# A change to a kernel

A Trainium2 kernel in Tile. Each change is traced through the code before it is run; then its result is given, and at the end why.

## The inputs

From the reference program:

~~~python
D_MODEL = 1024
BATCH = 1
SEQ = 512
DEPTH = 1
CHUNK = 64
N_META = 16
Q_BLOCK = 128
HEAD_DIM = 64
ROPE_DIM = HEAD_DIM // 4
ROPE_THETA = 500000.0
SB_HEADS = 8
DSA_HEADS = 8
KV_LATENT = 128
NOPE_DIM = HEAD_DIM - ROPE_DIM
IDX_HEADS = 8
IDX_DIM = 64
TOPK_MAX = 256
N_GROUPS = 4
EXP_PER_GROUP = 8
N_EXPERTS = N_GROUPS * EXP_PER_GROUP
TOP_E = 2
D_EXPERT = 512
EXPERT_BLOCK = 128
NORM_EPS = 1e-6
SB_W = SB_HEADS * HEAD_DIM
DSA_W = DSA_HEADS * HEAD_DIM
SPLITS = (SB_W, SB_W, SB_W, DSA_W, KV_LATENT, ROPE_DIM, IDX_HEADS * IDX_DIM, IDX_DIM, IDX_HEADS, D_MODEL, D_MODEL)
IN_WIDTH = 3 * SB_W + DSA_W + KV_LATENT + ROPE_DIM + IDX_HEADS * IDX_DIM + IDX_DIM + IDX_HEADS + 2 * D_MODEL
kernel_name = "hybrid_sb_dsa_hmoe_meta"
_drawn_inputs = setup_inputs
def setup_inputs(seed: int = 0) -> dict:
    key = jax.random.key(seed)
    ks = jax.random.split(key, 20)
    f32 = jnp.float32
    nrm = lambda k, shape, s: jax.random.normal(k, shape, f32) * s
    return {
        "x": nrm(ks[0], (BATCH, SEQ, D_MODEL), 1.0),
        "meta_tokens": nrm(ks[1], (N_META, D_MODEL), 1.0),
        "norm_mix_g": 1.0 + nrm(ks[2], (DEPTH, D_MODEL), 0.02),
        "w_in": nrm(ks[3], (DEPTH, D_MODEL, IN_WIDTH), D_MODEL ** -0.5),
        "w_uk": nrm(ks[4], (DEPTH, DSA_HEADS, KV_LATENT, NOPE_DIM), KV_LATENT ** -0.5),
        "w_uv": nrm(ks[5], (DEPTH, DSA_HEADS, KV_LATENT, HEAD_DIM), KV_LATENT ** -0.5),
        "w_up_a": nrm(ks[6], (DEPTH, SB_W, D_MODEL), SB_W ** -0.5),
        "w_up_b": nrm(ks[7], (DEPTH, DSA_W, D_MODEL), DSA_W ** -0.5),
        "w_o": nrm(ks[8], (DEPTH, D_MODEL, D_MODEL), D_MODEL ** -0.5),
        "norm_ffn_g": 1.0 + nrm(ks[9], (DEPTH, D_MODEL), 0.02),
        "w_group": nrm(ks[10], (DEPTH, D_MODEL, N_GROUPS), D_MODEL ** -0.5),
        "b_group": nrm(ks[11], (DEPTH, N_GROUPS), 0.01),
        "w_router": nrm(ks[12], (DEPTH, D_MODEL, N_EXPERTS), D_MODEL ** -0.5),
        "b_router": nrm(ks[13], (DEPTH, N_EXPERTS), 0.01),
        "w1": nrm(ks[14], (DEPTH, N_EXPERTS, D_MODEL, D_EXPERT), D_MODEL ** -0.5),
        "w3": nrm(ks[15], (DEPTH, N_EXPERTS, D_MODEL, D_EXPERT), D_MODEL ** -0.5),
        "w2": nrm(ks[16], (DEPTH, N_EXPERTS, D_EXPERT, D_MODEL), D_EXPERT ** -0.5),
        "norm_final_g": 1.0 + nrm(ks[17], (D_MODEL,), 0.02),
    }
def setup_inputs(seed=0):
    import zlib
    import numpy as np
    out = dict(_drawn_inputs(seed))
    spreads = {}
    factors = {'b_group': 3.206, 'b_router': 3.251, 'norm_final_g': 2.873}
    for name, (base, spread) in spreads.items():
        noise = np.random.default_rng([zlib.crc32(name.encode()), seed]).standard_normal(out[name].shape)
        drawn = base * np.exp(spread * noise) if base else spread * noise
        out[name] = __import__('jax').numpy.asarray(drawn.astype(out[name].dtype))
    for name, factor in factors.items():
        out[name] = (out[name] * factor).astype(out[name].dtype)
    return out
~~~

## The kernel

This version passes the check below. Parts that the changes do not touch are left out, as marked.

~~~python
from contextlib import ExitStack
import numpy as np
import concourse.bass as bass
import concourse.tile as tile
from concourse import mybir
from concourse._compat import with_exitstack
F32 = mybir.dt.float32
F32R = mybir.dt.float32r
F16 = mybir.dt.float16
BF16 = mybir.dt.bfloat16
I32 = mybir.dt.int32
U32 = mybir.dt.uint32
# ... lines 13 to 15 left out
D = 1024
T = 512
# ... lines 18 to 24 stand in the diff
EPS = 1e-6
NEG = -1e30
SLOT = 4224
CAP = 64
MAX_OV = 16
O_QA, O_KA, O_VA, O_QB, O_CKV, O_QI, O_KI, O_GA, O_GB = 0, 512, 1024, 1536, 2048, 2192, 2704, 2776, 3800
# ... lines 31 to 57 left out
def halves(n):
    return [(0, n)] if n <= 512 else [(0, n // 2), (n // 2, n)]
class Body:
    def __init__(self, ctx, tc, aps):
# ... lines 62 to 65 left out
        self.big = ent(tc.tile_pool(name="big", bufs=1))
        self.sm = ent(tc.tile_pool(name="sm", bufs=2))
        self.ps = ent(tc.tile_pool(name="ps", bufs=1, space=bass.MemoryType.PSUM))
        self.dr = ent(tc.tile_pool(name="dr", bufs=1, space=bass.MemoryType.DRAM))
# ... lines 70 to 74 left out
    def nm(self, s):
        self.n += 1
        return f"{s}{self.n}"
    def R(self, shape, dt=F32, s="r"):
# ... lines 79 to 87 stand in the diff
        return self.ps.tile([128, 512], F32, name=self.nm("tr"), tag="tr", bufs=2)
    def av(self):
        return self.ps.tile([128, 512], F32, name=self.nm("av"), tag="av", bufs=1)
    def S(self, shape, dt=F32, s="s", bufs=2, tag=None):
        return self.sm.tile(shape, dt, name=self.nm(s), tag=tag or s, bufs=bufs)
    def C(self, shape, dt=F32, s="c"):
        return self.cp.tile(shape, dt, name=self.nm(s), tag=self.nm(s), bufs=1)
    def queue(self, shape, *pieces):
        self.loads.append((shape, pieces))
# ... lines 97 to 104 left out
    def take(self):
        self.run_ahead(max(self.ahead, 1))
        t = self.issued[self.taken]
        self.issued[self.taken] = None
# ... lines 109 to 122 stand in the diff
            self.nc.scalar.activation(hi, src, AF.Copy)
            self.nc.vector.tensor_tensor(lo, src, hi.bitcast(F32), ALU.subtract)
        else:
            self.nc.scalar.activation(hi, src, AF.Copy, scale=scale)
            self.nc.vector.scalar_tensor_tensor(lo, src, scale, hi.bitcast(F32), op0=ALU.mult, op1=ALU.subtract)
    def setup(self):
# ... lines 129 to 137 left out
        self.srope = self.C([128, 128], F32R, "srope")
# ... lines 139 to 141 left out
        self.gat = [self.dr.tile([128, 8, 512], F32, name=f"gate{i}", tag=f"gate{i}") for i in range(2)]
        self.u2d = self.dr.tile([T, D], F32, name="u2d", tag="u2d")
        self.y2d = self.dr.tile([2 * T, D], F32, name="y2d", tag="y2d")
        win = a["w_in"].rearrange("(c p) n -> p c n", p=128)
        def unit(*cols):
            for kh in range(2):
                pc, at = [], 0
                for c0, n in cols:
                    pc.append((lambda t, at=at, n=n: t[:, :, at:at + n],
# ... lines 151 to 177 stand in the diff
                for kp in range(2):
                    self.queue([128, 2, 512], (lambda t: t, v[:, 2 * kp:2 * kp + 2, 512 * nh:512 * nh + 512]))
        v = a["w_o"].rearrange("(c p) n -> p c n", p=128)
        for nh in range(2):
# ... lines 182 to 190 left out
    def expert_pieces(self, w1, w3, w2):
# ... lines 192 to 197 left out
        for g in range(4):
            r.append(([128, 1, 1024], v[:, g:g + 1, :]))
# ... lines 200 to 206 stand in the diff
        nc.vector.tensor_scalar(ms[:rows], ss[:rows], 1.0 / D, EPS, op0=ALU.mult, op1=ALU.add)
# ... lines 208 to 210 left out
    def stage_u(self):
        nc, a = self.nc, self.a
# ... lines 213 to 226 stand in the diff
            x, rows = (xs[b], 128) if b < NB else (xm, NM)
# ... lines 228 to 230 left out
            if b < NB:
                for q in range(2):
# ... lines 233 to 235 left out
                    for i in range(2):
                        c0 = NM + 128 * b
                        self.pair_split(self.uH[2 * q + i][:, :, c0:c0 + 128], self.uL[2 * q + i][:, :, c0:c0 + 128],
                                        p[:, 256 * i:256 * i + 256].rearrange("p (c n) -> p c n", c=2))
            else:
                p = self.tr()
                for i in range(8):
                    nc.tensor.transpose(p[:, 16 * i:16 * i + 16], xn[:NM, 128 * i:128 * i + 128], self.idt[:NM, :NM])
# ... lines 244 to 251 stand in the diff
                nc.vector.tensor_copy(um[:, 2 * i:2 * i + 2].rearrange("p c (r m) -> p c r m", r=4)[:, :, :, 0:NM],
                                      u[i][:, :, 0:NM].bitcast(F32).unsqueeze(2).to_broadcast([128, 2, 4, NM]))
    def ust(self, c, b):
        if b < NB:
            cols = slice(NM + 128 * b, NM + 128 * b + 128)
            return self.uH[c // 2][:, c % 2, cols], self.uL[c // 2][:, c % 2, cols]
        return self.umH[:, c, :], self.umL[:, c, :]
    def proj_nat(self, blocks, n, evac):
        nc = self.nc
        w = [self.split(self.take(), n if n < 256 else None) for _ in range(2)]
        for i, b in enumerate(blocks):
# ... lines 263 to 265 left out
            for c in range(8):
                hi, lo = w[c // 4]
                sh, sl = self.ust(c, b)
# ... lines 269 to 292 stand in the diff
        v = [i[:, :n].rearrange(f"p ({' '.join(names)}) -> p {' '.join(names)}", **kw) for i in t]
        nc.gpsimd.tensor_tensor(v[0], x1, cos, ALU.mult)
        nc.gpsimd.tensor_tensor(v[1], x2, sin, ALU.mult)
# ... lines 296 to 299 left out
    def cossin(self, b0, nb):
        r = []
        for c in (C_COS, C_SIN):
            r.append(self.cs[:, c + 8 * b0:c + 8 * (b0 + nb)].rearrange("p (b f) -> p b f", b=nb))
# ... lines 304 to 318 stand in the diff
            kr, ki = c[:, :, 128:144], c[:, :, 144:208]
# ... lines 320 to 327 left out
        self.kr = self.R([128, NK], F32R, "kr")
        self.kiHL = self.R([128, 2, NK], F32R, "kiHL")
        self.ckv = self.R([128, 2, NK], F32R, "ckv")
        self.ckm = self.C([128, 2, 128], F32R, "ckm")
        for j in range(3):
# ... lines 333 to 338 left out
            for q, c0, n in ((p, NM, T), (pm, 0, NM)):
# ... lines 340 to 342 left out
                else:
                    t = self.kiHL if j == 1 else self.ckv
                    self.pair_split(t[:, 0, c0:c0 + n], t[:, 1, c0:c0 + n], q[:, :n])
            if j == 2:
# ... lines 347 to 353 stand in the diff
        for i in range(2):
            for bb in range(2):
                x = t[i][:, bb].rearrange("p (h f) -> p h f", h=8)
                cos, sin = self.cossin(2 * i + bb, 1)
                self.rope(x[:, :, 0:8], x[:, :, 8:16], x[:, :, 0:8], x[:, :, 8:16],
                          cos.to_broadcast([128, 8, 8]), sin.to_broadcast([128, 8, 8]), [128, 8, 8])
        return t
    def q_pair_from_nat(self, t, g, scale):
        p = self.tr()
        for b in range(4):
# ... lines 364 to 370 stand in the diff
            nc.scalar.activation(q[s, i], p[s], AF.Copy, scale=scale)
            nc.vector.scalar_tensor_tensor(q[d, i], p[s], scale, q[s, i].bitcast(F32), op0=ALU.mult, op1=ALU.subtract)
        return q
    def logits(self, q, i, j, hl, diag=False):
        nc = self.nc
        r = []
        nk = NM + 128 * (j + 1)
        for x0, x1 in halves(nk):
            p = self.mm()
            st = q[:, i, 128 * j:128 * j + 128]
            d = diag and x1 == nk
            nc.tensor.matmul(p[:, :x1 - x0], st, hl[:, 0, x0:x1], start=True, stop=False)
            nc.tensor.matmul(p[:, :x1 - x0], st, hl[:, 1, x0:x1], start=False, stop=not d)
            if d:
                nc.tensor.matmul(p[:, x1 - x0 - 128:x1 - x0], self.idb, self.maskb, start=False, stop=True)
            r.append((x0, x1, p[:, :x1 - x0]))
        return r
    OFF = [0, 144, 416, 816]
    def stage_scores(self):
        nc = self.nc
        self.sc = self.C([128, 1344], F32, "score")
        nat = self.nat_q()
        for g in range(4):
            q = self.q_pair_from_nat(nat, g, 1.0)
            for i in range(2):
# ... lines 396 to 402 stand in the diff
                        if h == 0:
                            nc.vector.tensor_scalar(o, r[:, :x1 - x0], w, 0.0, op0=ALU.mult, op1=ALU.add)
                        else:
                            nc.vector.scalar_tensor_tensor(o, r[:, :x1 - x0], w, o, op0=ALU.mult, op1=ALU.add)
        for j in range(4):
            o = self.OFF[j] + NM + 128 * j + 64
# ... lines 409 to 421 stand in the diff
        vm = self.R([128, 8, 128], F32R, "VM")
        self.nc.gpsimd.memset(vm.bitcast(F32), 0.0)
        return v, vm
    def v_put(self, v, vm, b, p, h0, nh):
# ... lines 426 to 428 left out
        else:
            for par in range(2):
                rows = slice(64 * par, 64 * par + 64)
                t = vm[rows, h0:h0 + nh, :].rearrange("p (g r) f -> p g r f", r=2)[:, :, par, :]
                s = src[rows].rearrange("p (g r) f -> p g r f", r=2)[:, :, par, :]
# ... lines 434 to 440 stand in the diff
                                  a[j][:, :, 0:NM].unsqueeze(2).to_broadcast([128, 2, 2, NM]))
# ... lines 442 to 452 stand in the diff
            nc.tensor.matmul(o, vm[:, h, :], mt, start=True, stop=False)
            for kt in range(4):
                n = 128 * (4 - kt)
                p = self.tr()
# ... lines 457 to 549 stand in the diff
        for b in range(5):
            p = self.mm()
# ... lines 552 to 554 left out
                s = [self.ckm[:, k, :] for k in range(2)]
# ... lines 556 to 637 stand in the diff
        for b in range(NB):
# ... lines 639 to 645 stand in the diff
        nc.scalar.dma_start(wr[:, :, 4:36], a["w_router"].rearrange("(p c) n -> p c n", p=128))
        br = self.C([128, 36], F32, "br")
        nc.scalar.dma_start(br[:, 0:4], a["b_group"].partition_broadcast(128))
        nc.scalar.dma_start(br[:, 4:36], a["b_router"].partition_broadcast(128))
        self.g2, self.wr, self.br = g2, wr, br
        for nh in range(2):
# ... lines 652 to 663 left out
    def route(self, b):
        nc, cs = self.nc, self.cs
        if b == 0:
# ... lines 667 to 671 left out
            nc.gpsimd.memset(self.onesb, 1.0)
# ... lines 673 to 683 stand in the diff
            for i in range(4):
                nc.tensor.transpose(p[:, 128 * i:128 * i + 128], uv[:, 4 * q + i, :], self.idt)
            (nc.scalar.copy if q else nc.vector.tensor_copy)(ut[q].rearrange("p c n -> p (c n)"), p)
# ... lines 687 to 693 stand in the diff
        lg = self.S([128, 36], F32, "lg")
        nc.vector.tensor_tensor(lg, lq[:, 0:36], self.br, ALU.add)
# ... lines 696 to 715 left out
        gi = softmax_top(lg[:, 0:4], 4, g8)
# ... lines 717 to 727 left out
        gt = self.S([128, 2], F32, "gt")
# ... lines 729 to 742 left out
    def slots(self):
        nc, cs = self.nc, self.cs
        cnt = self.av()[:, 0:32]
# ... lines 746 to 763 stand in the diff
        look(cs[:, C_PAR:C_PAR + 32], par)
        look(cs[:, C_COL:C_COL + 32], col)
# ... lines 766 to 796 left out
        nc.vector.tensor_tensor(self.tok, tp[:, 32:64], emp, ALU.add)
        self.dst = self.C([128, 32], I32, "dst")
# ... lines 799 to 806 stand in the diff
        nc.vector.tensor_tensor(o2, io, en[0:1].unsqueeze(1).to_broadcast(sh), ALU.is_lt)
        nc.vector.tensor_tensor(o1, o1, o2, ALU.mult)
# ... lines 809 to 811 left out
        nc.vector.tensor_reduce(oe, o1, axis=AX.X, op=ALU.add)
# ... lines 813 to 821 left out
    def x_pair(self, x):
        nc = self.nc
        xv = x.rearrange("t (p c) -> t c p", c=8)
        xs = []
        for q in range(2):
# ... lines 827 to 833 stand in the diff
            xs.append(t)
        return xs
    def up(self, xs, par, get):
        nc = self.nc
        p = self.mm()
        for g in range(4):
            hi, lo = self.split(get())
            for c in range(2):
# ... lines 842 to 855 stand in the diff
    def down(self, hid, get, ytile, yrows):
# ... lines 857 to 867 left out
        nc.scalar.activation(ytile[yrows, 0:512], o[0][0:64], AF.Copy)
# ... lines 869 to 875 stand in the diff
        for e in range(NE + 1):
            pr, par = divmod(e, 2)
            if e == 0:
# ... lines 879 to 885 stand in the diff
                g1 = self.up(xs[pr], par, self.take)
# ... lines 887 to 896 left out
        with self.tc.For_i(0, n, 1) as i:
# ... lines 898 to 903 left out
            xs = self.x_pair(x)
            w = [a[k][bass.ds(e, 1)].rearrange("o r f -> (o r) f") for k in ("w1", "w3", "w2")]
            pieces = iter(self.expert_pieces(*w))
            def get():
                shape, src = next(pieces)
# ... lines 909 to 922 stand in the diff
            h = self.h[b]
            for k in range(2):
                y = self.R([128, D], F32, "yin")
# ... lines 926 to 932 stand in the diff
def block_kernel(ctx: ExitStack, tc: tile.TileContext, **aps):
    s = Body(ctx, tc, aps)
    s.setup()
# ... lines 936 to 944 stand in the diff
    s.ahead = 20
# ... lines 946 to 971 left out
~~~

## The check

Each version is built for the chip and then run in the instruction-level simulator with its race detector on. The run must end, and the outputs must be finite and agree with the reference within bounds. A version can fail by a data race, a semaphore race, a deadlock, NaN or inf, wrong values, a read of memory that it has not written, or a refusal by the build. The simulator fills memory that was never written with NaN and refuses most reads of bytes that still belong to an earlier tile. Tile gives a tile its slot at its first write; tiles of one tag take their slots in the order in which the code first writes them, while other ready work may be reordered; a deadlock over slots is found when the kernel is built.

## Change 1, to the kernel above

~~~diff
--- before.py
+++ after.py
@@ -18,7 +18,7 @@
 NM = 16
 NK = T + NM
 NB = 4
-NH = 8
+NHEAD = 8
 HD = 64
 NE = 32
 DE = 512
@@ -79,9 +79,13 @@
         return self.big.tile(shape, dt, name=self.nm(s), tag="R", bufs=self.NR)
     def W(self, shape, dt=F32R, s="w"):
         return self.big.tile(shape, dt, name=self.nm(s), tag="W", bufs=self.NW)
-    def Tt(self, shape, dt=F32, s="t"):
-        return self.big.tile(shape, dt, name=self.nm(s), tag="T", bufs=self.NT)
-    NR, NW, NT = 26, 8, 10
+    def P(self, shape, dt=F32, s="p"):
+        return self.big.tile(shape, dt, name=self.nm(s), tag="P", bufs=self.NP)
+    def A(self, shape, dt=F32, s="a"):
+        return self.big.tile(shape, dt, name=self.nm(s), tag="A", bufs=self.NA)
+    def H(self, shape, dt=F32, s="h"):
+        return self.big.tile(shape, dt, name=self.nm(s), tag="H", bufs=self.NH)
+    NR, NW, NP, NA, NH = 27, 8, 4, 4, 6
     def mm(self):
         return self.ps.tile([128, 512], F32, name=self.nm("mm"), tag="mm", bufs=5)
     def tr(self):
@@ -109,14 +113,14 @@
         self.taken += 1
         self.run_ahead()
         return t
-    def split(self, raw, n=None):
+    def split(self, raw, n=None, eng=None):
         shape = [128] + list(raw.shape[1:])
         hi, lo = self.W(shape), self.W(shape)
         r, h, l = raw, hi, lo
         if n is not None:
             r, h, l = raw[:, :, :n], hi[:, :, :n], lo[:, :, :n]
         self.nc.scalar.activation(h, r, AF.Copy)
-        self.nc.vector.tensor_tensor(l, r, h.bitcast(F32), ALU.subtract)
+        (eng or self.nc.vector).tensor_tensor(l, r, h.bitcast(F32), ALU.subtract)
         return hi, lo
     def pair_split(self, hi, lo, src, scale=None):
         if scale is None:
@@ -151,27 +155,26 @@
                                win[:, 4 * kh:4 * kh + 4, c0:c0 + n]))
                     at += n
                 self.queue([128, 4, 256], *pc)
+        def unit128(c0):
+            self.queue([128, 8, 128], (lambda t: t, win[:, :, c0:c0 + 128]))
         unit((O_CKV, 144), (O_KI, 72))
         unit((O_QI, 256))
         unit((O_QI + 256, 256))
         unit((O_VA, 256))
         unit((O_VA + 256, 256))
-        gates = [O_GA + 256 * i for i in range(4)] + [O_GB + 256 * i for i in range(4)]
-        self.gate_units = 0
-        order = []
-        for g2 in range(2):
-            order += [("a", g2), ("g",), ("g",)]
-        order += [("b", 0), ("b", 1), ("g",), ("g",), ("g",), ("g",)]
-        gi = 0
-        for o in order:
-            if o[0] == "a":
-                unit((O_QA + 256 * o[1], 256))
-                unit((O_KA + 256 * o[1], 256))
-            elif o[0] == "b":
-                unit((O_QB + 256 * o[1], 256))
+        self.gate_n = 0
+        for g in range(4):
+            if g == 0:
+                unit128(O_QA)
+                unit128(O_KA)
+            if g < 3:
+                unit128(O_QA + 128 * (g + 1))
+                unit128(O_KA + 128 * (g + 1))
             else:
-                unit((gates[gi], 256))
-                gi += 1
+                unit((O_QB, 256))
+                unit((O_QB + 256, 256))
+            for i in range(4 * g, 4 * g + 4):
+                unit128((O_GA if i < 8 else O_GB) + 128 * (i % 8))
         for w in ("w_up_a", "w_up_b"):
             v = a[w].rearrange("(c p) n -> p c n", p=128)
             for nh in range(2):
@@ -200,7 +203,7 @@
         return r
     def rstd(self, x, rows=128):
         nc = self.nc
-        junk = self.Tt([128, D], F32, "junk")
+        junk = self.A([128, D], F32, "junk")
         ss = self.S([128, 1], F32, "ss")
         nc.scalar.activation(junk[:rows], x, AF.Square, accum_out=ss[:rows])
         ms = self.S([128, 1], F32, "ms")
@@ -213,14 +216,14 @@
         self.uH = [self.R([128, 2, NK], F32R, "uH") for _ in range(4)]
         self.uL = [self.R([128, 2, NK], F32R, "uL") for _ in range(4)]
         xs = []
-        xm = self.Tt([128, D], F32, "xm")
+        xm = self.P([128, D], F32, "xm")
         nc.scalar.dma_start(xm[:NM], a["meta_tokens"])
         for b in range(NB):
-            t = self.Tt([128, D], F32, "x")
+            t = self.A([128, D], F32, "x")
             nc.sync.dma_start(t, a["x"][128 * b:128 * b + 128])
             xs.append(t)
             if b == 0:
-                gb = self.Tt([128, D], F32, "gmix")
+                gb = self.P([128, D], F32, "gmix")
                 nc.scalar.dma_start(gb, a["norm_mix_g"].partition_broadcast(128))
             self.run_ahead(1 if b == 1 else 0)
         for b in range(NB + 1):
@@ -244,8 +247,8 @@
                 for i in range(4):
                     self.pair_split(self.uH[i][:, :, 0:NM], self.uL[i][:, :, 0:NM],
                                     p[:, 32 * i:32 * i + 32].rearrange("p (c n) -> p c n", c=2))
-        self.umH = self.Tt([128, 8, 128], F32R, "umH")
-        self.umL = self.Tt([128, 8, 128], F32R, "umL")
+        self.umH = self.R([128, 8, 128], F32R, "umH")
+        self.umL = self.R([128, 8, 128], F32R, "umL")
         for um, u in ((self.umH, self.uH), (self.umL, self.uL)):
             nc.vector.memset(um.bitcast(F32), 0.0)
             for i in range(4):
@@ -269,24 +272,20 @@
                 for k, (s, m) in enumerate(((sh, hi), (sh, lo), (sl, hi))):
                     nc.tensor.matmul(o, s, m[:, c % 4, :n], start=(c == 0 and k == 0), stop=(c == 7 and k == 2))
             evac(b, o)
-    def proj_t(self, evac, keys=False):
-        nc = self.nc
-        w = [self.split(self.take()) for _ in range(2)]
-        cols = [(0, 264), (264, 528)] if keys else [(NM, NK)]
-        for j in range(2):
-            for x0, x1 in cols:
-                p = self.mm()
-                for c in range(8):
-                    hi, lo = w[c // 4]
-                    wh = hi[:, c % 4, 128 * j:128 * j + 128]
-                    wl = lo[:, c % 4, 128 * j:128 * j + 128]
-                    uh, ul = self.uH[c // 2][:, c % 2, x0:x1], self.uL[c // 2][:, c % 2, x0:x1]
-                    for k, (s, m) in enumerate(((wh, uh), (wh, ul), (wl, uh))):
-                        nc.tensor.matmul(p[:, :x1 - x0], s, m, start=(c == 0 and k == 0), stop=(c == 7 and k == 2))
-                evac(j, x0, x1, p[:, :x1 - x0])
+    def proj_t(self, evac, keys=False, eng=None):
+        nc = self.nc
+        hi, lo = self.split(self.take(), eng=eng)
+        for x0, x1 in [(0, 264), (264, 528)] if keys else [(NM, NK)]:
+            p = self.mm()
+            for c in range(8):
+                uh, ul = self.uH[c // 2][:, c % 2, x0:x1], self.uL[c // 2][:, c % 2, x0:x1]
+                for k, (s, m) in enumerate(((hi, uh), (hi, ul), (lo, uh))):
+                    nc.tensor.matmul(p[:, :x1 - x0], s[:, c, :], m, start=(c == 0 and k == 0), stop=(c == 7 and k == 2))
+            evac(x0, x1, p[:, :x1 - x0])
     def rope(self, o1, o2, x1, x2, cos, sin, shape):
         nc = self.nc
-        t = [self.S([128, 4 * 64], F32, "rp", bufs=4) for _ in range(4)]
+        tt = self.H([128, 4, 64], F32, "rp")
+        t = [tt[:, i, :] for i in range(4)]
         n = int(np.prod(shape[1:]))
         names = "abc"[:len(shape) - 1]
         kw = {k: v for k, v in zip(names, shape[1:])}
@@ -304,15 +303,15 @@
         return r
     def stage_c(self):
         nc = self.nc
-        cn = self.Tt([128, 4, 216], F32, "cn")
-        cm = self.Tt([128, 1, 216], F32, "cm")
+        cn = self.P([128, 4, 216], F32, "cn")
+        cm = self.H([128, 1, 216], F32, "cm")
         self.wi = self.C([128, 4, 8], F32, "wi")
         def evac(b, p):
             nc.scalar.activation(cn[:, b, :] if b < NB else cm[:, 0, :], p, AF.Copy)
         self.proj_nat(list(range(5)), 216, evac)
         nc.vector.tensor_copy(self.wi, cn[:, :, 208:216])
-        xt = self.Tt([128, 4, 2, 128], F32, "xt")
-        xtm = self.Tt([128, 1, 2, 128], F32, "xtm")
+        xt = self.P([128, 4, 2, 128], F32, "xt")
+        xtm = self.H([128, 1, 2, 128], F32, "xtm")
         for c, x, b0, nb in ((cn, xt, 0, 4), (cm, xtm, 4, 1)):
             nc.gpsimd.memset(x[:, :, 0, :], 0.0)
             cos, sin = self.cossin(b0, nb)
@@ -347,7 +346,7 @@
                 self.pair_split(self.ckm[:, 0, :], self.ckm[:, 1, :], pm[:, 0:128])
     def nat_q(self):
         nc = self.nc
-        t = [self.Tt([128, 2, 512], F32, "nat") for _ in range(2)]
+        t = [self.P([128, 2, 512], F32, "nat") for _ in range(2)]
         for u in range(2):
             self.proj_nat(list(range(4)), 256, lambda b, p: nc.scalar.activation(
                 t[b // 2][:, b % 2, 256 * u:256 * u + 256], p, AF.Copy))
@@ -364,7 +363,7 @@
             self.nc.tensor.transpose(p[:, 128 * b:128 * b + 128], t[b // 2][:, b % 2, 128 * g:128 * g + 128], self.idt)
         return self.q_pair(p, scale)
     def q_pair(self, p, scale):
-        q = self.Tt([128, 2, 512], F32R, "Q")
+        q = self.P([128, 2, 512], F32R, "Q")
         self.pair_split(q[0:64, 0], q[64:128, 0], p[0:64], scale) if False else None
         nc = self.nc
         for i, (s, d) in enumerate(((slice(0, 64), slice(64, 128)), (slice(64, 128), slice(0, 64)))):
@@ -396,7 +395,7 @@
                 h = 2 * g + i
                 for j in range(4):
                     for x0, x1, p in self.logits(q, i, j, self.kiHL):
-                        r = self.Tt([128, 400], F32, "relu")
+                        r = self.H([128, 400], F32, "relu")
                         nc.scalar.activation(r[:, :x1 - x0], p, AF.Relu)
                         o = self.sc[:, self.OFF[j] + x0:self.OFF[j] + x1]
                         w = self.wi[:, j, h:h + 1]
@@ -409,13 +408,22 @@
             nc.gpsimd.memset(self.sc[0:64, o:o + 64], -3.0e38)
     def stage_topk(self, j):
         nc = self.nc
-        nk = NM + 128 * (j + 1)
+        nk = self.WID[j]
         w = self.sc[:, self.OFF[j]:self.OFF[j] + nk]
-        for r in range(16):
-            m8 = self.S([128, 8], F32, "m8")
-            nc.vector.max(m8, w)
-            nc.vector.match_replace(w, m8, w, -3.4e38)
-        nc.vector.tensor_scalar(w, w, -3.2e38, NEG, op0=ALU.is_gt, op1=ALU.mult)
+        if j == 0:
+            nc.vector.tensor_scalar(w, w, -1.0, None, op0=ALU.mult)
+            back = w[:, ::-1]
+            for r in range((nk - 128) // 8):
+                m8 = self.S([128, 8], F32, "m8")
+                nc.vector.max(m8, back)
+                nc.vector.match_replace(back, m8, back, -3.4e38)
+            nc.vector.tensor_scalar(w, w, -3.2e38, NEG, op0=ALU.is_lt, op1=ALU.mult)
+        else:
+            for r in range(16):
+                m8 = self.S([128, 8], F32, "m8")
+                nc.vector.max(m8, w)
+                nc.vector.match_replace(w, m8, w, -3.4e38)
+            nc.vector.tensor_scalar(w, w, -3.2e38, NEG, op0=ALU.is_gt, op1=ALU.mult)
         nc.gpsimd.memset(w[0:64, nk - 64:nk], NEG)
     def v_tiles(self):
         v = [self.R([128, 8, 128], F32R, "V") for _ in range(4)]
@@ -434,7 +442,7 @@
                 self.pair_split(t[:, :, 0:64], t[:, :, 64:128], s)
     def attend(self, a, v, vm, g, ym, yout):
         nc = self.nc
-        am = self.Tt([128, 4, 128], F32, "am")
+        am = self.H([128, 4, 128], F32, "am")
         nc.gpsimd.memset(am, 0.0)
         for j in range(4):
             nc.gpsimd.tensor_copy(am[:, j].rearrange("p (i r m) -> p i r m", i=2, r=2)[:, :, :, 0:NM],
@@ -442,11 +450,11 @@
         pm = self.tr()
         for j in range(4):
             nc.tensor.transpose(pm[:, 128 * j:128 * j + 128], am[:, j], self.idt)
-        mt = self.Tt([128, 512], F32R, "mt")
+        mt = self.H([128, 512], F32R, "mt")
         nc.scalar.activation(mt, pm, AF.Copy)
         for r in (32, 96):
             nc.vector.tensor_tensor(mt[r:r + 32], pm[r:r + 32], mt[r:r + 32].bitcast(F32), ALU.subtract)
-        yf = self.Tt([128, 512], F32, "yf")
+        yf = self.H([128, 512], F32, "yf")
         for i in range(2):
             h = 2 * g + i
             o = self.av()
@@ -457,93 +465,86 @@
                 for j in range(kt, 4):
                     nc.tensor.transpose(p[:, 128 * (j - kt):128 * (j - kt) + 128],
                                         a[j][:, i, NM + 128 * kt:NM + 128 * kt + 128], self.idt)
-                t = self.Tt([128, 2, 512], F32R, "aT")
+                t = self.A([128, 2, 512], F32R, "aT")
                 self.pair_split(t[:, 0, :n], t[:, 1, :n], p[:, :n])
                 for s in range(2):
                     nc.tensor.matmul(o[:, 128 * kt:], v[kt][:, h, :], t[:, s, :n],
                                      start=False, stop=(kt == 3 and s == 1))
             top, bot = (slice(0, 64), slice(64, 128)) if i == 0 else (slice(64, 128), slice(0, 64))
-            tmp = self.Tt([128, 512], F32, "yt")
+            tmp = self.H([128, 512], F32, "yt")
             nc.scalar.activation(tmp[top], o[bot], AF.Copy)
             nc.vector.tensor_tensor(yf[top], o[top], tmp[top], ALU.add)
         y = self.R([128, 2, 512], F32R, ym)
         self.pair_split(y[:, 0], y[:, 1], yf)
         yout.append(y)
     def gate_unit(self):
-        u = self.gate_units
-        self.gate_units += 1
-        nc = self.nc
-        def evac(j, x0, x1, p):
-            s = self.Tt([128, 512], F32, "gst")
+        u = self.gate_n
+        self.gate_n += 1
+        nc = self.nc
+        def evac(x0, x1, p):
+            s = self.H([128, 512], F32, "gst")
             nc.scalar.activation(s, p, AF.Copy)
-            nc.scalar.dma_start(self.gat[u // 4][:, 2 * (u % 4) + j, :], s)
-        self.proj_t(evac)
-    def stage_a(self):
-        nc = self.nc
+            nc.scalar.dma_start(self.gat[u // 8][:, u % 8, :], s)
+        self.proj_t(evac, eng=nc.gpsimd)
+    def a_values(self):
         v, vm = self.v_tiles()
         for u in range(2):
             self.proj_nat(list(range(5)), 256, lambda b, p: self.v_put(v, vm, b, p, 4 * u, 4))
+        self.va = v, vm
         self.ya = []
-        for g2 in range(2):
-            qs, ks = [], []
-            self.proj_t(lambda j, x0, x1, p: qs.append(self.q_pair(p, 0.125)))
-            hl = {}
-            def evk(j, x0, x1, p):
-                if x0 == 0:
-                    hl[j] = [self.R([128, 2, NK], F32R, "HL") for _ in range(2)]
-                for i in range(2):
-                    s = slice(64 * i, 64 * i + 64)
-                    for d in (s, slice(64 - 64 * i, 128 - 64 * i)):
-                        nc.scalar.activation(hl[j][i][d, 0, x0:x1], p[s], AF.Copy)
-                    for d in (s, slice(64 - 64 * i, 128 - 64 * i)):
-                        nc.vector.tensor_tensor(hl[j][i][d, 1, x0:x1], p[s], hl[j][i][s, 0, x0:x1].bitcast(F32), ALU.subtract)
-            self.proj_t(evk, keys=True)
-            for gg in range(2):
-                self.a_pair(2 * g2 + gg, qs[gg], hl[gg], v, vm)
-                self.stage_topk(3 - (2 * g2 + gg))
-                self.gate_unit()
-    def a_pair(self, g, q, hl, v, vm):
+    def a_qk(self):
+        nc = self.nc
+        qs = []
+        self.proj_t(lambda x0, x1, p: qs.append(self.q_pair(p, 0.125)))
+        hl = [self.R([128, 2, NK], F32R, "HL") for _ in range(2)]
+        def evk(x0, x1, p):
+            for i in range(2):
+                s = slice(64 * i, 64 * i + 64)
+                for d in (s, slice(64 - 64 * i, 128 - 64 * i)):
+                    nc.scalar.activation(hl[i][d, 0, x0:x1], p[s], AF.Copy)
+                for d in (s, slice(64 - 64 * i, 128 - 64 * i)):
+                    nc.vector.tensor_tensor(hl[i][d, 1, x0:x1], p[s], hl[i][s, 0, x0:x1].bitcast(F32), ALU.subtract)
+        self.proj_t(evk, keys=True)
+        return qs[0], hl
+    WID = [NM + 128 * (j + 1) for j in range(4)]
+    PLACE = {3: (0, 0), 2: (1, 0), 1: (2, 0), 0: (2, 544)}
+    LEN = [1056, 800, 832]
+    def view(self, t, j):
+        k, o = self.PLACE[j]
+        return t[k][:, o:o + 2 * self.WID[j]].rearrange("p (i n) -> p i n", i=2)
+    def a_weights(self, q, hl):
         nc = self.nc
         tl = [self.R([128, 1056], F32, "Z") for _ in range(3)]
         te = [self.R([128, 1056], F32, "E") for _ in range(3)]
-        wid = [NM + 128 * (j + 1) for j in range(4)]
-        place = {3: (0, 0), 2: (1, 0), 1: (2, 0), 0: (2, 544)}
-        def view(t, j):
-            k, o = place[j]
-            return t[k][:, o:o + 2 * wid[j]].rearrange("p (i n) -> p i n", i=2)
+        n = self.LEN
         for j in (3, 2, 1, 0):
             for i in range(2):
                 for x0, x1, p in self.logits(q, i, j, hl[i], diag=True):
-                    nc.scalar.activation(view(tl, j)[:, i, x0:x1], p, AF.Copy)
-                    nc.scalar.activation(view(te, j)[:, i, x0:x1], p, AF.Abs)
-        n = [1056, 800, 832]
+                    nc.scalar.activation(self.view(tl, j)[:, i, x0:x1], p, AF.Copy)
+            k = self.PLACE[j][0]
+            if j != 1:
+                nc.gpsimd.tensor_scalar(te[k][:, :n[k]], tl[k][:, :n[k]], 40.0, None, op0=ALU.min)
         for k in range(3):
-            nc.scalar.activation(te[k][:, :n[k]], te[k][:, :n[k]], AF.Exp, scale=-1.0)
+            nc.scalar.activation(te[k][:, :n[k]], te[k][:, :n[k]], AF.Exp)
         for k in range(3):
             nc.scalar.activation(te[k][:, :n[k]], te[k][:, :n[k]], AF.Ln, bias=1.0)
-        for k in range(3):
-            z, e = tl[k][:, :n[k]], te[k][:, :n[k]]
-            nc.vector.scalar_tensor_tensor(e, z, 0.0, e, op0=ALU.max, op1=ALU.add)
         for j in (3, 2, 1, 0):
+            k = self.PLACE[j][0]
+            if j != 0:
+                z, e = tl[k][:, :n[k]], te[k][:, :n[k]]
+                nc.vector.tensor_tensor(e, z, e, ALU.max)
             for i in range(2):
-                e = view(te, j)[:, i, ::-1]
+                e = self.view(te, j)[:, i, ::-1]
                 nc.vector.tensor_tensor_scan(e, e, e, 0.0, ALU.add, ALU.max)
-        for k in range(3):
-            z, e = tl[k][:, :n[k]], te[k][:, :n[k]]
-            nc.gpsimd.tensor_tensor(z, z, e, ALU.subtract)
-            nc.scalar.activation(z, z, AF.Exp)
-        self.attend([view(tl, j) for j in range(4)], v, vm, g, "ya", self.ya)
-    def stage_b(self):
+            if j != 1:
+                z, e = tl[k][:, :n[k]], te[k][:, :n[k]]
+                nc.gpsimd.tensor_tensor(z, z, e, ALU.subtract)
+                nc.scalar.activation(z, z, AF.Exp)
+        return [self.view(tl, j) for j in range(4)]
+    def b_values(self):
         nc, a = self.nc, self.a
-        nat = self.nat_q()
-        uk = self.Tt([128, 8, 128], F32, "uk")
-        nc.gpsimd.memset(uk, 0.0)
-        for r in range(2):
-            nc.sync.dma_start(uk[:, :, 64 * r + 16:64 * r + 64], a["w_uk"].rearrange("h c n -> c h n"))
-        ukH, ukL = self.R([128, 8, 128], F32R, "ukH"), self.R([128, 8, 128], F32R, "ukL")
-        self.pair_split(ukH, ukL, uk)
-        uv = self.Tt([128, 8, 64], F32, "uv")
-        nc.sync.dma_start(uv, a["w_uv"].rearrange("h c d -> c h d"))
+        uv = self.A([128, 8, 64], F32, "uv")
+        nc.scalar.dma_start(uv, a["w_uv"].rearrange("h c d -> c h d"))
         uvr = self.R([128, 2, 512], F32R, "uvr")
         self.pair_split(uvr[:, 0], uvr[:, 1], uv.rearrange("p h d -> p (h d)"))
         v, vm = self.v_tiles()
@@ -556,82 +557,85 @@
             for k, (x, y) in enumerate(((0, 0), (0, 1), (1, 0))):
                 nc.tensor.matmul(p, s[x], uvr[:, y], start=(k == 0), stop=(k == 2))
             self.v_put(v, vm, b, p, 0, 8)
+        self.vb = v, vm
         self.yb = []
-        for g in range(4):
-            q = self.q_pair_from_nat(nat, g, 0.125)
-            hls = []
-            for i in range(2):
-                h = 2 * g + i
-                hl = self.R([128, 2, NK], F32R, "HL")
-                for x0, x1 in halves(NK):
-                    p = self.mm()[:, :x1 - x0]
-                    nc.tensor.matmul(p, ukH[:, h], self.ckv[:, 0, x0:x1], start=True, stop=False)
-                    nc.tensor.matmul(p, ukH[:, h], self.ckv[:, 1, x0:x1], start=False, stop=False)
-                    nc.tensor.matmul(p, ukL[:, h], self.ckv[:, 0, x0:x1], start=False, stop=False)
-                    nc.tensor.matmul(p, self.srope, self.kr[:, x0:x1], start=False, stop=True)
-                    self.pair_split(hl[:, 0, x0:x1], hl[:, 1, x0:x1], p)
-                hls.append(hl)
-            tl = [self.R([128, 1056], F32, "L") for _ in range(3)]
-            wid = [NM + 128 * (j + 1) for j in range(4)]
-            place = {3: (0, 0), 2: (1, 0), 1: (2, 0), 0: (2, 544)}
-            def view(j):
-                k, o = place[j]
-                return tl[k][:, o:o + 2 * wid[j]].rearrange("p (i n) -> p i n", i=2)
-            for i in range(2):
-                mx = self.S([128, 8], F32, "mx")
-                for j in (3, 2, 1, 0):
-                    for k, (x0, x1, p) in enumerate(self.logits(q, i, j, hls[i])):
-                        bias = self.sc[:, self.OFF[j] + x0:self.OFF[j] + x1]
-                        c = j if k == 0 else 4
-                        nc.vector.tensor_tensor_reduce(view(j)[:, i, x0:x1], p, bias, 1.0, -3.0e38, ALU.add, ALU.max, mx[:, c:c + 1])
-                nc.vector.tensor_tensor(mx[:, 3:4], mx[:, 3:4], mx[:, 4:5], ALU.max)
-                nm = self.S([128, 4], F32, "nmx")
-                nc.vector.tensor_scalar(nm, mx[:, 0:4], -1.0, None, op0=ALU.mult)
-                sm_ = self.S([128, 4], F32, "smx")
-                for j in (3, 2, 1, 0):
-                    w = view(j)[:, i]
-                    nc.scalar.activation(w, w, AF.Exp, bias=nm[:, j:j + 1], accum_out=sm_[:, j:j + 1])
-                rc = self.S([128, 4], F32, "rcx")
-                nc.vector.reciprocal(rc, sm_)
-                for j in (3, 2, 1, 0):
-                    w = view(j)[:, i]
-                    nc.vector.tensor_scalar(w, w, rc[:, j:j + 1], None, op0=ALU.mult)
-            self.attend([view(j) for j in range(4)], v, vm, g, "yb", self.yb)
-            self.gate_unit()
-    def stage_mix(self):
+    def b_keys(self):
         nc, a = self.nc, self.a
-        ups = []
-        self.zH, self.zL = [], []
-        ta = []
-        for br, y in ((0, self.ya), (1, self.yb)):
-            gt = []
-            for q in range(4):
-                t = self.R([128, 2, 512], F32, "gate")
-                nc.sync.dma_start(t, self.gat[br][:, 2 * q:2 * q + 2, :])
-                gt.append(t)
-            for t in gt:
-                nc.scalar.activation(t, t, AF.Sigmoid)
-            for nh in range(2):
-                w = [self.split(self.take()) for _ in range(2)]
-                for d in range(4):
-                    dd = 4 * nh + d
-                    p = self.mm()
-                    for c in range(4):
-                        hi, lo = w[c // 2]
-                        wh, wl = hi[:, c % 2, 128 * d:128 * d + 128], lo[:, c % 2, 128 * d:128 * d + 128]
-                        for k, (s, m) in enumerate(((wh, 0), (wh, 1), (wl, 0))):
-                            nc.tensor.matmul(p, s, y[c][:, m, :], start=(c == 0 and k == 0), stop=(c == 3 and k == 2))
-                    g = gt[dd // 2][:, dd % 2, :]
-                    nc.vector.tensor_tensor(g, p, g, ALU.mult)
-                    if br == 1:
-                        o = ta[dd // 2][:, dd % 2, :]
-                        nc.gpsimd.tensor_tensor(o, o, g, ALU.add)
-                        if dd % 2 == 0:
-                            self.zH.append(self.R([128, 2, 512], F32R, "zH"))
-                            self.zL.append(self.R([128, 2, 512], F32R, "zL"))
-                        self.pair_split(self.zH[dd // 2][:, dd % 2, :], self.zL[dd // 2][:, dd % 2, :], o)
-            if br == 0:
-                ta = gt
+        uk = self.A([128, 8, 128], F32, "uk")
+        nc.gpsimd.memset(uk, 0.0)
+        for r in range(2):
+            nc.scalar.dma_start(uk[:, :, 64 * r + 16:64 * r + 64], a["w_uk"].rearrange("h c n -> c h n"))
+        self.uk = self.R([128, 8, 128], F32R, "ukH"), self.R([128, 8, 128], F32R, "ukL")
+        self.pair_split(self.uk[0], self.uk[1], uk)
+    def b_weights(self, nat, g):
+        nc = self.nc
+        ukH, ukL = self.uk
+        q = self.q_pair_from_nat(nat, g, 0.125)
+        hls = []
+        for i in range(2):
+            h = 2 * g + i
+            hl = self.R([128, 2, NK], F32R, "HL")
+            for x0, x1 in halves(NK):
+                p = self.mm()[:, :x1 - x0]
+                nc.tensor.matmul(p, ukH[:, h], self.ckv[:, 0, x0:x1], start=True, stop=False)
+                nc.tensor.matmul(p, ukH[:, h], self.ckv[:, 1, x0:x1], start=False, stop=False)
+                nc.tensor.matmul(p, ukL[:, h], self.ckv[:, 0, x0:x1], start=False, stop=False)
+                nc.tensor.matmul(p, self.srope, self.kr[:, x0:x1], start=False, stop=True)
+                self.pair_split(hl[:, 0, x0:x1], hl[:, 1, x0:x1], p)
+            hls.append(hl)
+        tl = [self.R([128, 1056], F32, "L") for _ in range(3)]
+        for i in range(2):
+            mx = self.S([128, 8], F32, "mx")
+            for j in (3, 2, 1, 0):
+                for k, (x0, x1, p) in enumerate(self.logits(q, i, j, hls[i])):
+                    bias = self.sc[:, self.OFF[j] + x0:self.OFF[j] + x1]
+                    c = j if k == 0 else 4
+                    nc.vector.tensor_tensor_reduce(self.view(tl, j)[:, i, x0:x1], p, bias, 1.0, -3.0e38, ALU.add, ALU.max, mx[:, c:c + 1])
+            nc.vector.tensor_tensor(mx[:, 3:4], mx[:, 3:4], mx[:, 4:5], ALU.max)
+            nm = self.S([128, 4], F32, "nmx")
+            nc.vector.tensor_scalar(nm, mx[:, 0:4], -1.0, None, op0=ALU.mult)
+            sm_ = self.S([128, 4], F32, "smx")
+            for j in (3, 2, 1, 0):
+                w = self.view(tl, j)[:, i]
+                nc.scalar.activation(w, w, AF.Exp, bias=nm[:, j:j + 1], accum_out=sm_[:, j:j + 1])
+            rc = self.S([128, 4], F32, "rcx")
+            nc.vector.reciprocal(rc, sm_)
+            for j in (3, 2, 1, 0):
+                w = self.view(tl, j)[:, i]
+                nc.vector.tensor_scalar(w, w, rc[:, j:j + 1], None, op0=ALU.mult)
+        return [self.view(tl, j) for j in range(4)]
+    def gate_load(self, br):
+        gt = []
+        for q in range(4):
+            t = self.R([128, 2, 512], F32, "gate")
+            self.nc.scalar.dma_start(t, self.gat[br][:, 2 * q:2 * q + 2, :])
+            gt.append(t)
+        for t in gt:
+            self.nc.scalar.activation(t, t, AF.Sigmoid)
+        return gt
+    def up_half(self, br, nh):
+        nc = self.nc
+        if br == 1 and nh == 0:
+            self.zH, self.zL = [], []
+        y = self.yb if br else self.ya
+        w = [self.split(self.take()) for _ in range(2)]
+        for d in range(4):
+            dd = 4 * nh + d
+            p = self.mm()
+            for c in range(4):
+                hi, lo = w[c // 2]
+                wh, wl = hi[:, c % 2, 128 * d:128 * d + 128], lo[:, c % 2, 128 * d:128 * d + 128]
+                for k, (s, m) in enumerate(((wh, 0), (wh, 1), (wl, 0))):
+                    nc.tensor.matmul(p, s, y[c][:, m, :], start=(c == 0 and k == 0), stop=(c == 3 and k == 2))
+            g = self.gt[br][dd // 2][:, dd % 2, :]
+            nc.vector.tensor_tensor(g, p, g, ALU.mult)
+            if br == 1:
+                o = self.gt[0][dd // 2][:, dd % 2, :]
+                nc.gpsimd.tensor_tensor(o, o, g, ALU.add)
+                if dd % 2 == 0:
+                    self.zH.append(self.R([128, 2, 512], F32R, "zH"))
+                    self.zL.append(self.R([128, 2, 512], F32R, "zL"))
+                self.pair_split(self.zH[dd // 2][:, dd % 2, :], self.zL[dd // 2][:, dd % 2, :], o)
     def stage_o(self):
         nc, a = self.nc, self.a
         self.h = []
@@ -639,7 +643,7 @@
             t = self.R([128, D], F32, "h")
             nc.sync.dma_start(t, a["x"][128 * b:128 * b + 128])
             self.h.append(t)
-        g2 = self.Tt([128, D], F32, "gffn")
+        g2 = self.P([128, D], F32, "gffn")
         nc.scalar.dma_start(g2, a["norm_ffn_g"].partition_broadcast(128))
         wr = self.R([128, 8, 36], F32, "wr")
         nc.scalar.dma_start(wr[:, :, 0:4], a["w_group"].rearrange("(p c) n -> p c n", p=128))
@@ -673,11 +677,11 @@
             self.trib = self.C([128, 128], BF16, "trib")
             nc.vector.tensor_copy(self.trib, cs[:, C_TRI:C_TRI + 128])
         rs = self.rstd(self.h[b])
-        u2 = self.Tt([128, D], F32, "u2")
+        u2 = self.P([128, D], F32, "u2")
         nc.vector.scalar_tensor_tensor(u2, self.h[b], rs[:, 0:1], self.g2, op0=ALU.mult, op1=ALU.mult)
         nc.gpsimd.dma_start(self.u2d[128 * b:128 * b + 128, :], u2)
         lp = self.tr()
-        ut = [self.Tt([128, 4, 128], F32, "u2t") for _ in range(2)]
+        ut = [self.A([128, 4, 128], F32, "u2t") for _ in range(2)]
         uv = u2.rearrange("t (p c) -> t c p", c=8)
         for q in range(2):
             p = self.tr()
@@ -687,7 +691,7 @@
         lp = self.av()
         for c in range(8):
             nc.tensor.matmul(lp[:36, 0:128], self.wr[:, c, :], ut[c // 4][:, c % 4, :], start=(c == 0), stop=(c == 7))
-        lt = self.S([36, 128], F32, "lt")
+        lt = self.H([36, 128], F32, "lt")
         nc.vector.tensor_copy(lt, lp[:36, 0:128])
         lq = self.av()
         nc.tensor.transpose(lq[:, 0:36], lt, self.idt[:36, :36])
@@ -746,18 +750,18 @@
         for b in range(NB):
             nc.tensor.matmul(cnt, self.onesb, self.os[:, b, :], start=(b == 0), stop=(b == NB - 1))
         thr = cs[:, C_THR:C_THR + 7]
-        cn = self.S([128, 32], F32, "cnt")
+        cn = self.S([128, 32], F32, "cnt", bufs=1)
         nc.vector.tensor_copy(cn, cnt)
-        gt = self.S([128, 32, 7], F32, "cgt", bufs=1)
+        gt = self.H([128, 32, 7], F32, "cgt")
         nc.vector.tensor_tensor(gt, cn.unsqueeze(2).to_broadcast([128, 32, 7]), thr.unsqueeze(1).to_broadcast([128, 32, 7]), ALU.is_gt)
-        ex = self.S([128, 32], F32, "extra")
+        ex = self.S([128, 32], F32, "extra", bufs=1)
         nc.vector.tensor_reduce(ex, gt, axis=AX.X, op=ALU.add)
-        en = self.S([128, 32], F32, "exend")
+        en = self.S([128, 32], F32, "exend", bufs=1)
         nc.vector.tensor_tensor_scan(en, ex, ex, 0.0, ALU.add, ALU.max)
-        st = self.S([128, 32], F32, "exst")
+        st = self.S([128, 32], F32, "exst", bufs=1)
         nc.vector.tensor_tensor(st, en, ex, ALU.subtract)
         def look(tbl, out):
-            t = self.S([128, 8, 32], F32, "look", bufs=1)
+            t = self.H([128, 8, 32], F32, "look")
             nc.vector.tensor_tensor(t, self.eh.rearrange("p b k e -> p (b k) e"), tbl.unsqueeze(1).to_broadcast([128, 8, 32]), ALU.mult)
             nc.vector.tensor_reduce(out, t, axis=AX.X, op=ALU.add)
         par, col, base = (self.S([128, 8], F32, f"lk{i}") for i in range(3))
@@ -799,8 +803,8 @@
         nc.vector.scalar_tensor_tensor(self.dst, tp[:, 0:32], -1.0, emp, op0=ALU.add, op1=ALU.add)
         self.nov = self.C([1, 1], I32, "nov")
         nc.vector.tensor_copy(self.nov, en[0:1, 31:32])
-        o1 = self.Tt([1, MAX_OV, 32], F32, "ovo1")
-        o2 = self.Tt([1, MAX_OV, 32], F32, "ovo2")
+        o1 = self.H([1, MAX_OV, 32], F32, "ovo1")
+        o2 = self.H([1, MAX_OV, 32], F32, "ovo2")
         io = cs[0:1, C_I128:C_I128 + MAX_OV].unsqueeze(2).to_broadcast([1, MAX_OV, 32])
         sh = [1, MAX_OV, 32]
         nc.vector.tensor_tensor(o1, io, st[0:1].unsqueeze(1).to_broadcast(sh), ALU.is_ge)
@@ -827,7 +831,7 @@
             p = self.tr()
             for i in range(4):
                 nc.tensor.transpose(p[:, 128 * i:128 * i + 128], xv[:, 4 * q + i, :], self.idt)
-            t = self.Tt([128, 4, 2, 2, 64], F32R, "xs")
+            t = self.A([128, 4, 2, 2, 64], F32R, "xs")
             src = p.rearrange("p (c r n) -> p c r n", c=4, r=2)
             for r in range(2):
                 self.pair_split(t[:, :, r, 0, :], t[:, :, r, 1, :], src[:, :, r, :])
@@ -842,14 +846,14 @@
                 st = xs[(2 * g + c) // 4][:, (2 * g + c) % 4, par].rearrange("p s n -> p (s n)")
                 nc.tensor.matmul(p, st, hi[:, c, :], start=(g == 0 and c == 0), stop=False)
                 nc.tensor.matmul(p, st, lo[:, c, :], start=False, stop=(g == 3 and c == 1))
-        tmp = self.Tt([64, 512], F32, "etmp")
+        tmp = self.H([64, 512], F32, "etmp")
         nc.scalar.activation(tmp, p[64:128], AF.Copy)
         nc.vector.tensor_tensor(tmp, p[0:64], tmp, ALU.add)
         return tmp
     def hidden(self, g1, g3):
         nc = self.nc
         nc.scalar.activation(g1, g1, AF.Silu)
-        hid = self.Tt([64, 4, 128], F32, "hid")
+        hid = self.H([64, 4, 128], F32, "hid")
         nc.vector.tensor_tensor(hid.rearrange("t c p -> t p c"), g1.rearrange("t (p c) -> t p c", c=4),
                                 g3.rearrange("t (p c) -> t p c", c=4), ALU.mult)
         return hid
@@ -869,7 +873,7 @@
         nc.vector.tensor_copy(ytile[yrows, 512:1024], o[1][0:64])
     def stage_moe(self):
         nc = self.nc
-        X = [self.Tt([128, D], F32, "X") for _ in range(2)]
+        X = [self.P([128, D], F32, "X") for _ in range(2)]
         for x in X:
             nc.gpsimd.memset(x, 0.0)
         xs, ys, hid = {}, {}, {}
@@ -879,7 +883,7 @@
                 self.gather(X[0], 128, self.tok[:, 0:1])
             if e < NE and par == 0:
                 xs[pr] = self.x_pair(X[pr % 2])
-                ys[pr] = self.Tt([128, D], F32, "Y")
+                ys[pr] = self.P([128, D], F32, "Y")
                 if pr + 1 < NE // 2:
                     self.gather(X[(pr + 1) % 2], 128, self.tok[:, pr + 1:pr + 2])
             if e < NE:
@@ -909,14 +913,14 @@
                 t = self.R(shape, F32, "raw")
                 nc.sync.dma_start(t, src)
                 return t
-            y = self.Tt([128, D], F32, "Y")
+            y = self.P([128, D], F32, "Y")
             nc.gpsimd.memset(y[64:128], 0.0)
             g1 = self.up(xs, 0, get)
             self.down(self.hidden(g1, self.up(xs, 0, get)), get, y, slice(0, 64))
             self.scatter(y, ti[:, 1:2])
     def stage_out(self):
         nc, a = self.nc, self.a
-        gf = self.Tt([128, D], F32, "gfin")
+        gf = self.A([128, D], F32, "gfin")
         nc.scalar.dma_start(gf, a["norm_final_g"].partition_broadcast(128))
         yv = self.y2d.rearrange("(t k) d -> t k d", k=2)
         for b in range(NB):
@@ -926,7 +930,7 @@
                 nc.sync.dma_start(y, yv[128 * b:128 * b + 128, k, :])
                 nc.vector.scalar_tensor_tensor(h, y, self.gates[:, b, k:k + 1], h, op0=ALU.mult, op1=ALU.add)
             rs = self.rstd(h)
-            o = self.Tt([128, D], F32, "out")
+            o = self.A([128, D], F32, "out")
             nc.vector.scalar_tensor_tensor(o, h, rs[:, 0:1], gf, op0=ALU.mult, op1=ALU.mult)
             nc.sync.dma_start(a["out"][128 * b:128 * b + 128, :], o)
 @with_exitstack
@@ -936,9 +940,33 @@
     s.stage_u()
     s.stage_c()
     s.stage_scores()
-    s.stage_a()
-    s.stage_b()
-    s.stage_mix()
+    s.a_values()
+    aw = s.a_weights(*s.a_qk())
+    for g in range(4):
+        if g < 3:
+            nxt = s.a_weights(*s.a_qk())
+        else:
+            nat = s.nat_q()
+            s.b_keys()
+            nxt = s.b_weights(nat, 0)
+        s.attend(aw, *s.va, g, "ya", s.ya)
+        for j in ((3,), (2,), (1, 0), ())[g]:
+            s.stage_topk(j)
+        for _ in range(4):
+            s.gate_unit()
+        aw = nxt
+    s.b_values()
+    s.gt = [s.gate_load(0)]
+    for g in range(4):
+        if g < 3:
+            nxt = s.b_weights(nat, g + 1)
+        s.attend(aw, *s.vb, g, "yb", s.yb)
+        if g in (1, 2):
+            s.up_half(0, g - 1)
+        aw = nxt
+    s.gt.append(s.gate_load(1))
+    s.up_half(1, 0)
+    s.up_half(1, 1)
     s.ahead = 14
     s.stage_o()
     s.slots()
~~~

### Trace

**1. Hunks.**
- Module `NH` becomes `NHEAD`.
- Tag `T` (10 slots) splits into `P` (4), `A` (4) and `H` (6). `R` grows from 26 to 27.
- `split` gains `eng`. Loads for qa, ka and the gates become 128 columns wide, `[128, 8, 128]`.
- `rstd`'s `junk` moves to `A`.
- `stage_u`: `xm` and `gb` go to `P`, the four `x` tiles to `A`, and `umH`, `umL` to `R`.
- `proj_t` takes one unit. `rope` uses one `H` tile. `stage_c` uses `P` and `H`.
- `stage_topk(0)` selects the 16 lowest scores. `attend` uses `H` and `A`.
- The a and b stages are split and software-pipelined. Softplus is rewritten.
- `route`, `slots`, moe and out are retagged, and the main sequence is reordered.

**2. Space.** Bytes per partition before: R 26·4224 = 109824, W 8·4096 = 32768, T 10·4096 = 40960, sum 183552. After: R 114048, W 32768, P 16384, A 16384, H 6·2048 = 12288, sum 191872, so +8320. The `sm` pool loses `rp` 4096, `lt` 1024, `cgt` 896, `look` 1024 and four 128-byte halves 512, sum 7552. Net growth is 768 bytes. The constants are largely left out, so no total can be formed.

**3. Names.** Is any `Tt` user left? Every printed one is retagged, and methods reach the class `NH` only as `self.NH`. No printed line reads the module's old `NH`.

**4. Slots of `A` in `stage_u`.** The first loop is `for b in range(NB): t = self.A([128, D], F32, "x")` with `nc.sync.dma_start(t, ...)`.
- Trip 0: x0 takes A slot 1 of 4.
- Trip 1: x1 takes slot 2.
- Trip 3: x3 takes slot 4.

Nothing in this loop reads an x tile. The loop is printed whole: besides the x loads it holds the `gb` load into `P` and `run_ahead`. All four x tiles are therefore written, and hold their slots, before any reader.

**5. The fifth `A` tile.** The second loop starts with `x, rows = (xs[b], 128) if b < NB else (xm, NM)`; its next three lines are left out. They must make the `xn` that is transposed below them. `rstd` has the parameter `rows=128`, and `rows` is assigned here with the value `NM` for the meta block, so the normalisation of each block goes through `rstd`. This rests on the printed signature and that assignment.

Inside it stand `junk = self.A([128, D], F32, "junk")` and `nc.scalar.activation(junk[:rows], x, AF.Square, accum_out=ss[:rows])`. At b = 0 this activation is the first write of `junk`, and it reads x0.

**6. Can a slot come free for it?** The candidates are x0 to x3.
- x0 is read by this very activation, and again when it is scaled to `xn` with the resulting `rs`.
- x1, x2 and x3 are read at b = 1, 2 and 3, each by an activation that writes its own `junk`. Those tiles come later in tag `A`, so they cannot get a slot before the `junk` of b = 0.

Could reordering help? Independent ready work may run earlier, but every reader of an x tile is a `junk` write or depends on one through `ss`. The meta block uses `xm` in `P`, and its `junk` is fifth in line too. No release can precede the allocation, so the first `junk` waits for an x tile and every x tile waits for a `junk`. The old `T` tag had ten slots: four x, `xm`, `gb` and `junk` are seven, so the same lines fitted.

**7. `P` in the same stage.** `xm`, `gb`, then `cn`, `xt`: four, with `xm` and `gb` released after the loop. No wait there can close a cycle.

**8. `R` under pipelining.** At `a_weights` for pair 3, the live tiles are u 8, `kr` and `ckv` 2, V and VM 5, ya 2, the previous Z 3, HL 2, new Z 3 and finished E chains 0, sum 25 of 27. Raw loads add to this by an `ahead` that is not printed. At `b_weights(nat, 0)`: 15 + ya 3 + Z 3 + uk 2 + HL 2 + L 3 = 28. Here `attend` for g = 3 needs only `H`, `A`, `tr` and `av` slots until its final `y`, so it can drain Z before the third L tile is written. That brings it to 25.

**9. Load order.** QA0, KA0, then QA1, KA1 and gates 0–3, and so on; at g = 3 the two QB units and gates 12–15. The calls `a_qk`, `a_qk`, four `gate_unit`s, ..., `nat_q` consume in that order. `self.gat[u // 8][:, u % 8, :]` matches the queued columns.

**10. Softplus.** ln(1 + exp(min(z, 40))) followed by max with z: at the mask's huge negatives it gives 0, above 40 it gives z. For k = 2, the min runs after j = 0 is copied, the max at j = 1, and the subtraction at j = 0 after both scans. The values hold.

**11. Top-k for j = 0.** nk = 144, so (144−128)/8 = 2 rounds mark the 16 lowest of the negated scores. Rows 0–63 have 64 masked columns at +3.0e38, so those are taken and later overwritten with `NEG`. The reversed view drops the later index on ties. The selection is equivalent to the old one.

**12. Weighing.** The values and the load order appear sound, and the `R` peak can drain. The `A` cycle in steps 4 to 6 lies in the first compute stage and holds on every schedule, since tag order places `junk` behind four x tiles that only `junk` writers can release. The one unprinted link is the `rstd` call itself. The forecast is that the build finds a deadlock over the `A` slots in `stage_u`.

Verdict before the run: it deadlocks (chance of passing: 6 in 100).

### Result

The version deadlocked.

~~~text
DeadlockException: Deadlock detected!
Tile junk26_106 (needed by I-108, InstActivation from kernel.py::208) is waiting for a slot of tag 'A' of pool 'big' (bufs=4); all of that tag's slots are held by x20_93, x22_97, x24_102, x25_104.
If the tiles on a line above must be live at the same time, raise bufs= for their tag or give some of them another tag.
  line 996, in kernel: with tile.TileContext(nc) as tc:
~~~

## Trying a fix

Steps 4 to 6 found this fault: `junk26_106` is the first `junk`, the fifth tile of tag `A` (bufs=4), behind `x20_93`, `x22_97`, `x24_102` and `x25_104`. It needs a tag outside that cycle; `P` has two spare slots of the same 4096 bytes there.

~~~diff
--- before.py
+++ after.py
@@ -204,5 +204,5 @@
     def rstd(self, x, rows=128):
         nc = self.nc
-        junk = self.A([128, D], F32, "junk")
+        junk = self.P([128, D], F32, "junk")
         ss = self.S([128, 1], F32, "ss")
         nc.scalar.activation(junk[:rows], x, AF.Square, accum_out=ss[:rows])
~~~

In `stage_u`, `xm` and `gb` leave two `P` slots, and each `junk` is released after its one activation. In `route`, `gffn`, `junk` and `u2` also fit four; in `stage_out` the earlier `P` tiles are finished. The space total is unchanged. The remaining risks are the `R` peak of step 8 with raw loads whose number is not printed, the unprinted constants in the space total, and new arithmetic not reached before. A pass is somewhat likelier than not. Chance of passing: 64 in 100.

The patched version passed the check.

The run confirms that `junk` on tag `P` clears the slot cycle and that no second fault lay behind it for this check; the patched version was not run on a chip. It cures the fault and keeps the split of tag `T`. It gives up some slack: `junk` now takes turns with `xm`, `gb`, `cn` and later `u2` for four slots. Raising `NA` to 5 would also break this cycle, at 4096 more bytes per partition; that was not run, and the printed lines do not show whether there is room for it.

## Why change 1 failed

The rule comes from the check's text: a tile takes its slot at its first write, in code order within a tag; and, as the message shows, the next tile waits when all of that tag's slots are still held. Before the change these lines shared tag `T` with ten slots, where four x tiles, `xm`, `gb` and one `junk` make seven, so a `junk` could always be written and then release the way to the next.

On a chip. The build stops while the instructions are being ordered, so no program exists and nothing reaches a chip.

The trace in hindsight. Steps 4 to 6 decided it. The `rstd` call on x sits in left-out lines; step 5 inferred it from the signature, and the message confirms the activation and its waiting tile.

False in step 6: of the meta block, "its `junk` is fifth in line too". It is ninth among the printed `A` tiles, after four x and four `junk` tiles.

False in step 8: "finished E chains 0, sum 25 of 27". It omits the new pair's three `E` tiles; with them the count is 28 before any release.

False in step 11: rounds "mark the 16 lowest of the negated scores". `max` takes the 16 largest of them, which are the lowest scores.

The patched version settles the doubts on `R`, softplus and top-k as far as the check reaches.

To carry over. When one slot tag is split into smaller ones, count for each new tag the tiles already written that cannot be released before a new tile of that tag is written; if they fill its `bufs`, the build deadlocks.
